# A change to a kernel

A Trainium2 kernel in raw Bass. Each change is traced through the code before it is run; then its result is given, and at the end why.

## The inputs

From the reference program:

~~~python
D_MODEL = 1024
BATCH = 1
SEQ = 256
DEPTH = 2
CHUNK = 64
N_MEM = 256
N_BRANCH = 5
BRANCH_WIDTH = D_MODEL // 2
N_HEADS = 4
HEAD_DIM = BRANCH_WIDTH // N_HEADS
SB_BLOCK = 128
GMLP_BLOCK = 128
GM_GROUPS = 4
CONV_WIDTH = 4
ROPE_BASE = 10000.0
EPS = 1e-6
_first_inputs = first_inputs
_narrow_inputs = first_inputs
XA_HEADS = 4
XA_HD = D_MODEL // XA_HEADS
W_A = D_MODEL
H_A = 8
HD_A = W_A // H_A
CONV_A = 4
C_RG = 8.0
W_B = D_MODEL // 2
POOL_WINDOWS = (2, 4, 8, 16)
G_B = len(POOL_WINDOWS)
HD_B = W_B // G_B
IN_AB = 2 * W_A + W_B
OUT_AB = W_A + W_B
CONV_C = 31
D_FF = 3 * D_MODEL
CONV_F = 3
N_EVEN = (DEPTH + 1) // 2
N_ODD = DEPTH // 2
_drawn_inputs = setup_inputs
def setup_inputs(seed=0):
    out = dict(first_inputs(seed))
    for name, value in second_inputs(seed + 1).items():
        if name != "x":
            out[name + "_2"] = value
    return out
def setup_inputs(seed=0):
    import zlib
    import numpy as np
    out = dict(_drawn_inputs(seed))
    spreads = {}
    factors = {'ab_norm_2': 6.898,
     'a_conv_b_2': 4.79,
     'a_gate_x_b_2': 8.0,
     'a_gate_a_b_2': 8.0,
     'b_group_b_2': 8.0,
     'c_norm_2': 25.709,
     'c_b_pw1_2': 47.451,
     'c_dw_b_2': 36.162,
     'c_ln_g_2': 33.012,
     'c_ln_b_2': 64.0,
     'c_b_pw2_2': 52.904,
     'xa_norm_2': 8.0,
     'xa_mem_norm_2': 8.0,
     'f_norm_2': 4.029,
     'f_dw_b_2': 8.0,
     'final_norm_2': 7.738}
    for name, (base, spread) in spreads.items():
        noise = np.random.default_rng([zlib.crc32(name.encode()), seed]).standard_normal(out[name].shape)
        drawn = base * np.exp(spread * noise) if base else spread * noise
        out[name] = jnp.asarray(drawn.astype(out[name].dtype))
    for name, factor in factors.items():
        out[name] = (out[name] * factor).astype(out[name].dtype)
    return out
~~~

## The kernel

This version passes the check below. Parts that the changes do not touch are left out, as marked.

~~~python
import concourse.bass as bass
import numpy as np
from concourse import mybir
from contextlib import ExitStack
F32 = mybir.dt.float32
F32R = mybir.dt.float32r
I32 = mybir.dt.int32
ACT = mybir.ActivationFunctionType
ALU = mybir.AluOpType
AX = mybir.AxisListType
P = 128
S, D = 256, 1024
NT, KD = S // P, D // P
DEPTH = 2
W = D // 2
H, HD = 4, P
# ... lines 17 to 33 left out
C_ID, C_TRI, C_LKM, C_NB, C_MLN, C_GMM = 0, 128, 256, 640, 1024, 1152
C_DEC, C_INV, C_ONE = 1280, 2304, 2368
# ... lines 36 to 41 left out
    for at, inner, valid, other in ((C_LKM, -1.0, 0.0, -1.0), (C_NB, 0.0, -BIG, 0.0)):
# ... lines 43 to 49 left out
        at = C_DEC + 2 * P * h
# ... lines 51 to 58 left out
class Count:
# ... lines 60 to 66 left out
    def enter(self, stage, restart=False):
        self.now[0] = stage
        if restart:
            self.n = 0
# ... lines 71 to 82 left out
    def at(self, name, stage=None):
        if self.known is None:
            return 1
        return self.known[stage or self.stage, name]
    def has(self, name):
        return self.known is not None and (self.stage, name) in self.known
def build(nc, A, out, known):
    kn = known or [None] * 4
    now = [None]
    PC, SC, VC, GC = (Count(kn[i], now) for i in range(4))
    ctx = ExitStack()
    with ctx:
        def sb(name, shape, dt=F32):
            return ctx.enter_context(nc.sbuf_tensor(name, shape, dt))
        def sem(name):
            return ctx.enter_context(nc.semaphore(name))
        xs = sb("x_tokens", [P, NT, D])
        h_hi = sb("h_hi", [P, KD, S], F32R)
        h_lo = sb("h_lo", [P, KD, S], F32R)
        memT = sb("mem_features", [P, KD, S])
        raw = sb("weights_raw", [P, RAW, 1024])
        w_hi = sb("weights_hi", [P, SPLIT, 1024], F32R)
        w_lo = sb("weights_lo", [P, SPLIT, 1024], F32R)
        arena = sb("arena", [P, 24, 1024])
# ... lines 107 to 112 stand in the diff
        trig = sb("cos_sin", [P, 2, NT, 64])
        pos_i = sb("positions_int", [P, NT], I32)
        pos_f = sb("positions_float", [P, NT])
        bif = sb("gate_biases", [H, 2])
# ... lines 117 to 123 left out
        pe_done, act_done, vec_done, pool_done = (sem(n) for n in ("pe_done", "act_done", "vec_done", "pool_done"))
        raw_full = [sem(f"raw{i}_full") for i in range(RAW)]
        raw_free = [sem(f"raw{i}_free") for i in range(RAW)]
        hi_done = [sem(f"split{i}_hi_done") for i in range(SPLIT)]
        split_full = [sem(f"split{i}_full") for i in range(SPLIT)]
# ... lines 129 to 134 stand in the diff
        def tok(i):
            return arena[:, i, :].rearrange("p (t n) -> p t n", t=NT)
        def tok4(i):
            return arena[:, i, :].rearrange("p (t h n) -> p t h n", t=NT, h=H)
        def feat(i, n=1):
            return sec(i, n).rearrange("p (j s) -> p j s", s=S)
        def con(at, n=P):
            return cst[:, at:at + n]
        ident, ones = con(C_ID), con(C_ONE)
        def two(*names):
            return [(n, i) for n in names for i in range(2)]
        def four(*names):
            return [(n, i) for n in names for i in range(4)]
        GATES = lambda b: two(f"yT{b}") + four(f"gate{b}", f"up{b}")
        ORDER = {
            "pro": four("memT"),
            "L": ([("cols", 0)] + four("hT") + two("sbq", "sbk", "sbv", "sbz", "mk", "mv") + four("sbs")
                  + two("mlq", "mlk") + four("sbw") + two("mlv", "mlo", "mlz") + [("mlif", 0)]
                  + two("sby") + [("mlifT", 0)] + two( "rtq", "rtk", "rtv", "rtz") + [("mle", 0)] + four("mld", "mls")
                  + two("gmu", "gmv") + [("mln", 0)] + two("mly", "gmz") + two("rqT", "rkT") + four("rts")
# ... lines 155 to 166 stand in the diff
        PLACE, BEFORE = {}, {}
        for stage, order in ORDER.items():
            last = {}
# ... lines 170 to 183 left out
        def bank(C, name, i=0):
            return ps[PLACE[C.stage, name, i]]
        def halves(b):
# ... lines 187 to 217 left out
        def rest_units():
            got = []
            def add(split, units):
                got.extend((split, u) for u in units)
# ... lines 222 to 231 stand in the diff
                    if j < 6:
                        square(True, "f_w_up_2", l, j, 6 + j)
                    if j:
                        add(False, singles(dn[:, 4 * j - 4:4 * j, :]))
            def head_weights(name):
                return A[name][0].rearrange("h i j -> i h j")
            square(True, "ab_w_in_2", 0, 2, 3)
            add(False, [head_weights("a_gate_a_w_2"), head_weights("a_gate_x_w_2")])
            square(True, "ab_w_in_2", 0, 0, 1, 4)
# ... lines 241 to 249 stand in the diff
            return got
        KINDS = [sp_ for sp_, _ in layer_units(0)]
# ... lines 252 to 270 left out
        class Units:
            def __init__(self):
                self.l, self.plan = None, RPLAN
            def enter(self, l, plan):
                self.l, self.plan = l, plan
                self.splits = [u for u in plan if u[2] is not None]
# ... lines 277 to 288 left out
        def _(sp):
            sp.dma_start(cst[:, :], A["constants"]).then_inc(const_in, 16)
            sp.dma_start(xs[:, :, :], A["x"][0].rearrange("(t p) d -> p t d", p=P)).then_inc(x_in, 16)
            def load(src, r, l, before):
                kind, n = before
# ... lines 294 to 297 left out
                if l is not None:
                    sp.sem_inc(spare, 1)
                k, m = src.shape[1], src.shape[2]
                dst = raw[:, r, 0:k * m].rearrange("p (k m) -> p k m", k=k)
                if m < 64:
                    with nc.allow_non_contiguous_dma(reason="eight gate columns"):
                        sp.dma_start(dst, src).then_inc(raw_full[r], 16)
                else:
                    sp.dma_start(dst, src).then_inc(raw_full[r], 16)
# ... lines 307 to 316 left out
        def _(pool):
            GC.enter("pro")
            def link(ins, *names):
                ins.then_inc(pool_done, GC(*names))
                pool.wait_ge(pool_done, GC.n)
            def mem_gain(col, dst, c):
                for k in range(KD):
# ... lines 324 to 364 stand in the diff
            at = 0
            for name in ("ab_norm_2", "a_conv_w_2", "a_conv_b_2", "a_gate_x_b_2", "a_gate_a_b_2", "a_lambda_2",
                         "b_group_b_2", "b_scale_2"):
                ap = A[name][0]
# ... lines 369 to 377 left out
            dw = A["c_dw_w_2"][0].rearrange("k (r c) -> (k r) c", c=P)
            put(2, 0, dw[0:124, :])
            put(3, 0, dw[124:248, :])
            for l in range(DEPTH):
                at = 0
                for name in ("xa_norm_2", "xa_mem_norm_2", "f_norm_2", "f_dw_w_2", "f_dw_b_2"):
                    ap = A[name][l]
                    ap = ap.rearrange("k (r c) -> (k r) c", c=P) if len(ap.shape) == 2 else ap.rearrange(r128, c=P)
                    put(4 + l, at, ap)
                    at += ap.shape[0]
# ... lines 388 to 405 stand in the diff
                ins.then_inc(act_done, SC(*names))
                act.wait_ge(act_done, SC.n)
            units = Units()
            def emit(r, use, q, _):
                act.wait_ge(raw_full[r], units.count(16 * LAYER_UNITS // RAW, 16 * use))
                act.wait_ge(split_free[q % SPLIT], units.count(LAYER_SPLIT // SPLIT, q // SPLIT + 1))
                nc.scalar.activation(w_hi[:, q % SPLIT, :], raw[:, r, :], ACT.Copy).then_inc(hi_done[q % SPLIT], 1)
            split = splitter(act, SC, units, emit)
            def filled(name, i=0):
                split(PC.split_at((name, i)), AHEAD, PC.unit_at((name, i)))
                act.wait_ge(pe_done, PC.at((name, i)))
# ... lines 417 to 420 left out
            def copy(dst, name, i, func=ACT.Copy, *marks, view=None, **kw):
                b = filled(name, i)
                link(nc.scalar.activation(dst, (view(b) if view else b[:, :]), func, **kw), ("free", name, i), *marks)
            def rstd(name, n):
                act.wait_ge(vec_done, after_vec(name + ".ms"))
                link(nc.scalar.activation(st[:, 1, 0:n], st[:, 0, 0:n], ACT.Ln))
                link(nc.scalar.activation(st[:, 1, 0:n], st[:, 1, 0:n], ACT.Exp, scale=-0.5), name + ".rstd")
            def sums(src, name):
                for t in range(NT):
                    link(nc.scalar.activation(sec(22), src[:, t, :], ACT.Square, accum_out=st[:, 0, t:t + 1]),
                         *([name + ".ss"] if t else []))
# ... lines 432 to 437 stand in the diff
                        k = 2 * i + j
                        link(nc.scalar.activation(h_hi[:, k, :], b[:, j, :], ACT.Copy, scale=c[:, col + k:col + k + 1]),
                             *(["hT%d" % i] if j else []))
            SC.enter("pro")
            units.enter(None, [])
            act.wait_ge(mem_in, 32)
            act.wait_ge(pool_done, GC.at("eps", "pro"))
# ... lines 445 to 453 left out
            act.wait_ge(pe_done, PC.at("end"))
            act.wait_ge(vec_done, after_vec("end"))
            act.sem_inc(arrived, 1)
            act.wait_ge(arrived, 3)
            act.sem_clear(act_done)
            act.sem_clear(pe_done)
            act.sem_clear(vec_done)
            act.sem_clear(pool_done)
            act.sem_clear(arrived)
            act.sem_inc(go, 1)
            with act.Fori(0, DEPTH) as l:
# ... lines 465 to 467 left out
                act.wait_ge(go, l + 1)
                act.sem_inc(spare, 1)
# ... lines 470 to 536 left out
                def head_norm(name):
                    act.wait_ge(vec_done, after_vec(name + ".cen"))
                    act.wait_ge(pool_done, GC.at("mloz"))
# ... lines 540 to 563 left out
                def gates(b):
# ... lines 565 to 569 left out
                    elif b == 0:
                        act.wait_ge(pool_done, GC.at("mloz"))
# ... lines 572 to 589 left out
                act.wait_ge(act_done, SC.n)
                act.sem_inc(arrived, 1)
            def plain_norm(col, name="h"):
                norm_T(col, cols2, name)
            assert known is None or SC.split == LAYER_SPLIT
            SC.enter("AB", True)
            SC.split = 0
            units.enter(None, RPLAN)
            act.wait_ge(go, DEPTH + 1)
            act.sem_inc(spare, 1)
# ... lines 600 to 610 stand in the diff
            plain_norm(COL_AB)
            for i in range(4):
                b = halves(filled("rec", i))
                for j in range(2):
                    ft = 2 * i + j
# ... lines 616 to 621 stand in the diff
                    for j in range(2):
# ... lines 623 to 628 stand in the diff
            for k in range(KD):
                link(nc.scalar.activation(feat(6, 2)[:, k, :], feat(6, 2)[:, k, :], ACT.Exp, scale=lam[:, 2, k:k + 1]),
# ... lines 631 to 652 stand in the diff
                    b = filled("s", h)
                    for t in range(NT):
                        link(nc.scalar.activation(pr[:, h * 512 + t * S:h * 512 + (t + 1) * S], b[:, t * S:(t + 1) * S], ACT.Exp,
                                                  scale=1.0 / 16, bias=st[:, 4, 2 * h + t:2 * h + t + 1],
# ... lines 657 to 662 left out
            def ffn(l):
                SC.enter(f"F{l}")
                act.wait_ge(vec_done, after_vec("end", f"X{l}"))
                plain_norm(COL_F[l] + 16)
                w0, b0 = COL_F[l] + 24, COL_F[l] + 96
                for j in range(6):
# ... lines 669 to 671 left out
                    for i in range(2):
                        b = halves(filled(f"g{j}", i))
                        for q in range(2):
                            f, ft = 2 * i + q, 4 * j + 2 * i + q
                            link(nc.scalar.activation(c[:, f, :], b[:, q, :], ACT.Identity, scale=cols2[:, w0 + 48 + ft:w0 + 49 + ft],
                                                      bias=cols2[:, b0 + ft:b0 + ft + 1]), f"tap{ft}")
# ... lines 678 to 684 left out
            for i in range(4):
                b = halves(filled("cb", i))
                for j in range(2):
                    ft = 2 * i + j
                    c = COL_C + 16 + ft
                    link(nc.scalar.activation(feat(0, 2)[:, ft, :], b[:, j, :], ACT.Sigmoid, bias=cols2[:, c:c + 1]),
                         *([("free", "cb", i), f"cb{i}"] if j else []))
            w0 = COL_C + 48
            for ft in range(KD):
                act.wait_ge(vec_done, after_vec(f"glu{ft}"))
# ... lines 695 to 700 stand in the diff
            link(nc.scalar.activation(sec(13)[:, 0:S], sec(13)[:, 0:S], ACT.Ln))
            link(nc.scalar.activation(sec(13)[:, 0:S], sec(13)[:, 0:S], ACT.Exp, scale=-0.5), "rstd")
            act.wait_ge(vec_done, after_vec("xhat"))
# ... lines 704 to 714 left out
        def _(dve):
            def link(ins, *names):
                ins.then_inc(vec_done, VC(*names))
                dve.wait_ge(vec_done, VC.n)
            tt, ts, stt = nc.vector.tensor_tensor, nc.vector.tensor_scalar, nc.vector.scalar_tensor_tensor
# ... lines 720 to 725 left out
            def filled(name, i=0):
                split(PC.split_at((name, i)), AHEAD, PC.unit_at((name, i)))
                dve.wait_ge(pe_done, PC.at((name, i)))
                return bank(VC, name, i)
            def after_act(name, stage=None):
                split(SC.split_at(name, stage))
                return SC.at(name, stage)
            def mean_square(name, n, width):
                dve.wait_ge(act_done, after_act(name + ".ss"))
                link(ts(st[:, 0, 0:n], st[:, 0, 0:n], 1.0 / width, EPS, ALU.mult, ALU.add), name + ".ms")
            def low_part(col, c):
                for i in range(4):
                    b = halves(filled("hT", i))
                    dve.wait_ge(act_done, after_act("hT%d" % i))
# ... lines 740 to 743 left out
            def normalise(src, dst, name, mark):
                mean_square(name, NT, D)
                dve.wait_ge(act_done, after_act(name + ".rstd"))
                for t in range(NT):
                    link(ts(dst[:, t, :], src[:, t, :], st[:, 1, t:t + 1], None, ALU.mult), *([mark] if t else []))
# ... lines 749 to 752 left out
            dve.wait_ge(mem_in, 32)
# ... lines 754 to 774 left out
            dve.wait_ge(act_done, after_act("trig"))
            link(ts(pos_f[:, :], pos_f[:, :], 1.0, None, ALU.mult), "end")
            dve.sem_inc(arrived, 1)
            with dve.Fori(0, DEPTH) as l:
# ... lines 779 to 781 left out
                dve.wait_ge(go, l + 1)
                dve.sem_inc(spare, 1)
# ... lines 784 to 786 left out
                for h in range(H):
                    e = sbr[:, h * TRI:(h + 1) * TRI]
                    b = bank(VC, "sbs", h)
                    dve.wait_ge(act_done, after_act(f"sbln{h}"))
                    link(stt(e, b[:, 0:TRI], 0.0, e, ALU.max, ALU.add))
                    link(tt(e, e, con(C_LKM, TRI), ALU.mult), f"sblk{h}")
                for n, (name, s) in enumerate((("mlq", 11), ("mlk", 12))):
                    for i in range(2):
                        b = halves(filled(name, i))
                        for j in range(2):
                            ft = 2 * i + j
                            dve.wait_ge(act_done, after_act(f"{name}.tap{ft | 1}"))
# ... lines 799 to 805 left out
                for h in range(H):
                    e = sbr[:, h * TRI:(h + 1) * TRI]
                    b = filled("sbw", h)
                    link(stt(e, b[:, 0:TRI], 0.0, con(C_NB, TRI), ALU.min, ALU.add), f"sblog{h}", ("free", "sbw", h))
                for t in range(NT):
                    b = filled("sby", t)
# ... lines 812 to 818 stand in the diff
                link(stt(gr[:, 0, :], gr[:, 0, :], 0.0, gr[:, 1, :], ALU.min, ALU.subtract))
                link(ts(gr[:, 1, :], gr[:, 0, :], 0.0, 1.0, ALU.mult, ALU.add))
# ... lines 821 to 826 left out
                for name, s, d in (("rtq", 0, 17), ("rtk", 1, 18)):
                    dve.wait_ge(act_done, after_act(name + "1"))
# ... lines 829 to 839 left out
                for h in range(H):
                    e = mlr[:, h * TRI:(h + 1) * TRI]
                    b = filled("mls", h)
                    dve.wait_ge(act_done, after_act(f"mld{h}"))
                    link(stt(e, b[:, 0:TRI], HD ** -0.5, e, ALU.mult, ALU.mult), f"mlsc{h}", ("free", "mls", h))
                dve.wait_ge(act_done, after_act("mln.abs"))
                link(tt(st[:, 2, :], st[:, 3, :], st[:, 2, :], ALU.max))
                link(nc.vector.reciprocal(st[:, 2, :], st[:, 2, :]))
                def head_norm(name, gate):
# ... lines 849 to 852 left out
                    dve.wait_ge(act_done, after_act(name + ".sq"))
                    link(nc.vector.tensor_reduce(st[:, 6, :], sec(9).rearrange("p (g n) -> p g n", g=8), AX.X, ALU.add))
                    link(ts(st[:, 0, :], st[:, 6, :], 1.0 / HD, EPS, ALU.mult, ALU.add), name + ".ms")
                    dve.wait_ge(act_done, after_act(name + ".rstd"))
# ... lines 857 to 862 left out
                dve.wait_ge(pool_done, GC.at("mloz"))
                head_norm("ml", 10)
                for t in range(NT):
                    dve.wait_ge(act_done, after_act(f"gmv{t}"))
# ... lines 867 to 876 left out
                dve.wait_ge(act_done, after_act("gm.rstd"))
                for t in range(NT):
                    link(ts(tok(20)[:, t, :], tok(20)[:, t, :], st[:, 7, 2 * t:2 * t + 1], st[:, 1, t:t + 1], ALU.subtract, ALU.mult))
                dve.wait_ge(small2_in, (l + 1) * 48)
# ... lines 881 to 888 left out
                dve.wait_ge(act_done, after_act("rtz1"))
# ... lines 890 to 900 left out
                dve.wait_ge(act_done, after_act("gmz1"))
                link(tt(sec(21), sec(21), sec(19), ALU.mult), "gmy")
                dve.wait_ge(act_done, after_act("xae3"))
                link(nc.vector.reciprocal(st[:, 5, :], st[:, 5, :]))
                mg = sec(11, 2).rearrange("p (t n) -> p t n", t=NT)
                def merge(b):
                    g = sec(8 if b % 2 == 0 else 19, 2).rearrange("p (t n) -> p t n", t=NT)
                    dve.wait_ge(act_done, after_act(f"gate{b}"))
# ... lines 909 to 928 left out
                dve.wait_ge(act_done, after_act("post.rstd"))
# ... lines 930 to 933 left out
                dve.sem_inc(arrived, 1)
            assert known is None or VC.split == LAYER_SPLIT
            VC.enter("AB", True)
            VC.split = 0
# ... lines 938 to 945 stand in the diff
            dve.wait_ge(act_done, after_act("lam.ln"))
            link(tt(lam[:, 1, :], lam[:, 1, :], lam[:, 0, :], ALU.add))
# ... lines 948 to 951 left out
            for i in range(4):
                b = halves(filled("rec", i))
                for j in range(2):
                    ft = 2 * i + j
                    dve.wait_ge(act_done, after_act(f"rec.tap{ft | 1}"))
                    for d in range(1, 4):
                        c = COL_AB + 8 + 8 * (3 - d) + ft
# ... lines 959 to 964 stand in the diff
            link(ts(sec(10, 2), sec(8, 2), 1.0, None, ALU.add))
            link(nc.vector.reciprocal(sec(10, 2), sec(10, 2)))
            link(stt(sec(8, 2), sec(8, 2), 2.0, sec(10, 2), ALU.mult, ALU.mult), "mult2")
            dve.wait_ge(act_done, after_act("mult"))
# ... lines 969 to 972 left out
            dve.wait_ge(act_done, after_act("gate"))
            link(tt(sec(10, 2), sec(10, 2), sec(0, 2), ALU.mult), "ya")
            dve.wait_ge(act_done, after_act("pu"))
            src = feat(12)
            for d in range(4):
# ... lines 978 to 984 left out
                src = dst
# ... lines 986 to 1002 left out
            def cross(l):
# ... lines 1004 to 1011 left out
                for h in range(H):
                    dve.wait_ge(act_done, after_act(f"e{h}"))
# ... lines 1014 to 1018 left out
            def ffn(l):
# ... lines 1020 to 1022 left out
                w0 = COL_F[l] + 24
                for j in range(6):
                    c = feat(6 + j % 2)
                    for i in range(2):
                        b = halves(filled(f"g{j}", i))
                        for q in range(2):
                            f, ft = 2 * i + q, 4 * j + 2 * i + q
                            dve.wait_ge(act_done, after_act(f"tap{ft | 1}"))
# ... lines 1031 to 1035 left out
                    dve.wait_ge(act_done, after_act(f"gelu{j}"))
# ... lines 1037 to 1046 left out
            for i in range(4):
                b = halves(filled("ca", i))
                dve.wait_ge(act_done, after_act(f"cb{i}"))
                for j in range(2):
                    ft = 2 * i + j
# ... lines 1052 to 1064 stand in the diff
            link(tt(feat(6, 2), feat(4, 2), bc, ALU.subtract), "cen")
            b = filled("var", 0)
            link(ts(sec(13)[:, 0:S], b[:, 0:S], 1.0 / D, EPS, ALU.mult, ALU.add), ("free", "var", 0), "var")
            dve.wait_ge(act_done, after_act("rstd"))
# ... lines 1069 to 1077 left out
        def _(pe):
# ... lines 1079 to 1082 left out
            def begin(name, i=0):
                before = BEFORE[PC.stage, name, i]
                if before is not None:
                    key = ("free", *before)
                    if SC.has(key):
                        pe.wait_ge(act_done, SC.at(key))
# ... lines 1089 to 1093 left out
            def end(ins, name, i=0):
                ins.then_inc(pe_done, PC((name, i)))
            def give_back():
                while owed:
                    free, n = owed.pop(0)
                    pe.wait_ge(pe_done, n)
                    pe.sem_inc(free, 1)
# ... lines 1101 to 1149 left out
            def project(kind, name, src=None, i0=0):
                (proj_T if kind == "T" else proj_F)(name, src, i0)
# ... lines 1152 to 1167 left out
            def turn(name, i, src, cols_per=2):
                b = halves(begin(name, i))
                for j in range(2):
                    for t in range(NT):
                        ins = nc.tensor.transpose(b[:, j, t * P:(t + 1) * P], src[:, t, (2 * i + j) * P:(2 * i + j + 1) * P], ident)
                end(ins, name, i)
# ... lines 1174 to 1180 left out
            pe.wait_ge(vec_done, VC.at("mem.n"))
# ... lines 1182 to 1184 left out
            for free in raw_free + split_free:
                pe.sem_inc(free, 1)
            pe.wait_ge(pe_done, PC.n)
            PC.marks["pro", "end"] = PC.n
            pe.sem_inc(arrived, 1)
            with pe.Fori(0, DEPTH) as l:
                PC.enter("L", True)
                PC.split = PC.unit = 0
# ... lines 1193 to 1199 stand in the diff
                norm_T()
                project("F", "sbq")
                project("F", "sbk")
                project("T", "sbv")
                project("T", "sbz")
                pe.wait_ge(pool_done, GC.at("mTg"))
                mTg = feat(15, 2)
# ... lines 1207 to 1248 left out
                pe.wait_ge(act_done, SC.at("sbw3"))
                for t in range(NT):
                    mix("sby", t, sbr, tok(2))
                pe.wait_ge(act_done, SC.at("mlif"))
# ... lines 1253 to 1273 left out
                pe.wait_ge(act_done, SC.at("mlk"))
# ... lines 1275 to 1294 left out
                pe.wait_ge(act_done, SC.at("rkT1"))
# ... lines 1296 to 1309 left out
                pe.wait_ge(act_done, SC.at("xaq1"))
# ... lines 1311 to 1322 left out
                def gates(b_, ready):
# ... lines 1324 to 1328 left out
                    pe.wait_ge(act_done, SC.at(f"yT{b_}"))
                    wide(f"up{b_}", feat(23), 0, 1)
                gates(0, "y01")
                for h in range(H):
                    pe.wait_ge(act_done, SC.at(f"xae{h}"))
# ... lines 1334 to 1340 left out
                pe.wait_ge(act_done, SC.at("xap3"))
# ... lines 1342 to 1355 left out
                pe.wait_ge(act_done, SC.at("mgT"))
# ... lines 1357 to 1359 left out
                pe.wait_ge(pe_done, PC.n)
                pe.sem_inc(arrived, 1)
# ... lines 1362 to 1368 left out
            pe.wait_ge(go, DEPTH + 1)
            pe.sem_inc(spare, 1)
            pe.wait_ge(rows2_in, ROWS2)
            for i, tiles in enumerate(([(0, 80, 0), (1, 48, COL_C), (2, 124, COL_C + 48), (3, 124, COL_C + 172), (4, 120, COL_F[0])],
# ... lines 1373 to 1386 stand in the diff
                for i in range(4):
                    pe.wait_ge(vec_done, VC.at(f"xr{i}"))
                    b = halves(begin(name, i))
# ... lines 1390 to 1404 left out
            owed.append((free, PC.n))
            pe.wait_ge(vec_done, VC.at("yb1"))
# ... lines 1407 to 1423 stand in the diff
                        for d in range(2):
                            ins = mm(b[:, t, :], q[:, 2 * h + d, t * P:(t + 1) * P], k[:, 2 * h + d, :], start=d == 0, stop=d == 1)
                    end(ins, "s", h)
                for h in range(H):
                    pe.wait_ge(vec_done, VC.at(f"pn{h}"))
                    b = halves(begin("p", h))
                    for m in range(2):
                        for t in range(NT):
# ... lines 1432 to 1438 stand in the diff
                    for d in range(2):
                        for m in range(2):
# ... lines 1441 to 1444 left out
                pe.wait_ge(act_done, SC.at("oT"))
# ... lines 1446 to 1462 left out
            PC.enter("C")
            norm_T()
# ... lines 1465 to 1470 stand in the diff
                ins = mm(b[:, 0:S], ones, feat(4, 2)[:, k, :], start=k == 0, stop=k == KD - 1)
            end(ins, "mu", 0)
            pe.wait_ge(act_done, SC.at("sq"))
# ... lines 1474 to 1477 left out
            pe.wait_ge(act_done, SC.at("silu"))
# ... lines 1479 to 1485 left out
COL_AB, COL_C, COL_F = 0, 80, (376, 496)
ROWS2 = 25 * 16
# ... lines 1488 to 1493 left out
def kernel(**inputs):
# ... lines 1495 to 1501 left out
    known, before = None, ()
    while known != before:
        before = known
        nc = _bacc.Bacc("TRN2", target_bir_lowering=False, num_devices=1)
        A = {n: nc.dram_tensor(f"in_{n}_dram", arrays[f"in_{n}_dram"].shape,
# ... lines 1507 to 1512 left out
~~~

## The check

Each version is built for the chip and then run in the instruction-level simulator with its race detector on. The run must end, and the outputs must be finite and agree with the reference within bounds. A version can fail by a data race, a semaphore race, a deadlock, NaN or inf, wrong values, a read of memory that it has not written, or a refusal by the build. The simulator fills memory that was never written with NaN and refuses most reads of bytes that still belong to an earlier tile. The race detector takes semaphore waits and drains, with what follows from them, as order. Queue order serves between TensorE's matmuls and transposes, except in the row-tile case below; on another engine it does not order a compute instruction's write after an earlier compute instruction's read, whatever the distance. It also counts as data races, when nothing orders them, two engines on one PSUM bank and 32-partition quadrant, reads included; two matmuls from different row tiles of one tiling mode into one bank and quadrant; and two Pool instructions in which different Q7 cores both read or both write the same 16 partitions, the cores being counted from each operand's start partition. A wait on an engine's compute instruction covers its earlier compute instructions. Most reads of SBUF or PSUM bytes last written under another tensor's name are refused, padding included.

## Change 1, to the kernel above

~~~diff
--- before.py
+++ after.py
@@ -107,6 +107,7 @@
         cst = sb("constants_sb", [P, C_ALL])
         wsT = sb("spatial_weights", [P, 4, P])
         rows = sb("vector_rows", [P, P])
+        rows2 = sb("vector_rows_2", [P, 6 * P])
         cols = sb("vector_columns", [P, 52])
         cols2 = sb("vector_columns_2", [P, 616])
         brow = sb("row_vectors", [P, 2048])
@@ -129,6 +130,7 @@
         split_free = [sem(f"split{i}_free") for i in range(SPLIT)]
         const_in, x_in, mem_in, small_in = sem("const_in"), sem("x_in"), sem("mem_in"), sem("small_in")
         small2_in, rows2_in, out_done = sem("small2_in"), sem("rows2_in"), sem("out_done")
+        rows_in = sem("rows_in")
         arrived, go, spare = sem("layer_arrived"), sem("layer_go"), sem("spare")
         def sec(i, n=1):
             return arena[:, i:i + n, :].rearrange("p a n -> p (a n)")
@@ -155,12 +157,12 @@
                   + [("wsT", 0)] + two("xaq", "xaz", "rty") + four("xas") + two("gmy")
                   + GATES(0) + four("xap") + GATES(1) + two("xay") + GATES(2) + GATES(3) + GATES(4)
                   + four("mgT", "o")),
-            "AB": ([("cols2", i) for i in range(2)] + four("memT", "hT") + four("rec", "ga", "gx") + four("gate")
+            "AB": ([("cols2", i) for i in range(2)] + four("hT", "rec", "memT", "ga", "gx", "gate")
                    + two("pu", "pl") + four("o")),
-            "C": four("hT", "cb", "ca") + two("mu", "var") + four("o"),
+            "C": four("hT", "cb", "ca", "k", "v") + two("mu", "var") + four("o"),
         }
         for s in range(DEPTH):
-            ORDER[f"X{s}"] = four("hT", "q", "k", "v", "s", "p", "oT", "o")
+            ORDER[f"X{s}"] = (four("k", "v") if s == 0 else []) + four("hT", "q", "s", "p", "oT", "o")
             ORDER[f"F{s}"] = (four("hT") + [("o", i) for i in range(4)]
                               + [g for j in range(6) for g in two(f"g{j}", f"u{j}")])
         HELD = {"sbw": "sbs"}
@@ -222,10 +224,12 @@
             def square(split, name, l, *cols):
                 for c in cols:
                     add(split, pairs(half(kmaj(A[name][l]), c)))
+            def memory_units(l):
+                for name in ("xa_wk_2", "xa_wv_2"):
+                    square(False, name, l, 0, 1)
             def cross_units(l):
                 square(True, "xa_wq_2", l, 0, 1)
-                for name in ("xa_wk_2", "xa_wv_2", "xa_wo_2"):
-                    square(False, name, l, 0, 1)
+                square(False, "xa_wo_2", l, 0, 1)
             def ffn_units(l):
                 dn = kmaj(A["f_w_down_2"][l])
                 for j in range(7):
@@ -241,9 +245,11 @@
             add(False, [head_weights("b_group_w_2")])
             for j in range(3):
                 add(False, singles(kmaj(A["ab_w_out_2"][0])[:, 4 * j:4 * j + 4, :]))
+            memory_units(0)
             cross_units(0)
             ffn_units(0)
             square(True, "c_w_pw1_2", 0, 2, 3, 0, 1)
+            memory_units(1)
             square(False, "c_w_pw2_2", 0, 0, 1)
             cross_units(1)
             ffn_units(1)
@@ -324,41 +330,19 @@
                     ins = nc.gpsimd.tensor_scalar(dst[:, k, :], memT[:, k, :], c[:, col + k:col + k + 1], None, ALU.mult)
                 ins.then_inc(pool_done, GC("mTg"))
             nc.gpsimd.memset(epsc[:, :], EPS).then_inc(pool_done, GC("eps"))
-            pool.dma_start(arena[:, 0:2, :], A["mem"][0].rearrange("(t p) d -> p t d", p=P)).then_inc(mem_in, 16)
-            with nc.allow_non_contiguous_dma(reason="one position per partition"):
-                pool.dma_start(pos_i[:, :], A["positions"][0].rearrange("(t p) -> p t", p=P)).then_inc(mem_in, 16)
-            with pool.Fori(0, DEPTH) as l:
-                GC.enter("L", True)
-                r128 = "(r c) -> r c"
-                pool.wait_ge(go, l + 1)
-                pool.sem_inc(spare, 1)
+            r128 = "(r c) -> r c"
+            def load_rows(l):
                 for src, r0, n in ((A["norm_pre"][l].rearrange(r128, c=P), 0, 8),
                                    (A["mem_norm"][l].rearrange(r128, c=P), 8, 8),
                                    (A["conv_q"][l].rearrange("k (r c) -> (k r) c", c=P), 16, 16),
                                    (A["conv_k"][l].rearrange("k (r c) -> (k r) c", c=P), 32, 16),
                                    (A["gm_bs"][l], 48, 4)):
-                    pool.dma_start(rows[r0:r0 + n, :], src).then_inc(small_in, 16)
-                for n, name in enumerate(("b_igate", "b_fgate")):
-                    with nc.allow_non_contiguous_dma(reason="one bias per partition"):
-                        pool.dma_start(bif[:, n:n + 1], A[name][l].rearrange("(h a) -> h a", a=1)).then_inc(small_in, 16)
-                for name, o, n in (("norm_post", 0, D), ("gm_ln_g", D, W), ("gm_ln_b", D + W, W)):
-                    pool.dma_start(brow[:, o:o + n], A[name][l].rearrange("(a n) -> a n", a=1).to_broadcast([P, n])).then_inc(small2_in, 16)
-                pool.wait_ge(act_done, SC.at("cols"))
-                mem_gain(8, feat(15, 2), cols)
-                pool.wait_ge(act_done, SC.at("mlz"))
-                nc.gpsimd.tensor_tensor(sec(10), sec(10), sec(9), ALU.mult).then_inc(pool_done, GC("mloz"))
-                pool.wait_ge(pool_done, GC.n)
-                pool.sem_inc(arrived, 1)
-                pool.wait_ge(arrived, (l + 1) * 4)
-                pool.sem_inc(spare, 1)
-                for s in (pe_done, act_done, vec_done, pool_done):
-                    pool.sem_clear(s)
-                pool.sem_inc(go, 1)
-            GC.enter("AB", True)
-            pool.wait_ge(go, DEPTH + 1)
-            pool.sem_inc(spare, 1)
-            R = lambda t: arena[:, 20, t * P:(t + 1) * P]
-            r128 = "(r c) -> r c"
+                    pool.dma_start(rows[r0:r0 + n, :], src).then_inc(rows_in, 16)
+            pool.dma_start(arena[:, 0:2, :], A["mem"][0].rearrange("(t p) d -> p t d", p=P)).then_inc(mem_in, 16)
+            with nc.allow_non_contiguous_dma(reason="one position per partition"):
+                pool.dma_start(pos_i[:, :], A["positions"][0].rearrange("(t p) -> p t", p=P)).then_inc(mem_in, 16)
+            load_rows(0)
+            R = lambda t: rows2[:, t * P:(t + 1) * P]
             todo = []
             def put(t, r, ap):
                 todo.append((R(t)[r:r + ap.shape[0], :], ap))
@@ -388,18 +372,44 @@
                 assert at == 120
             for dst, src in todo:
                 pool.dma_start(dst, src).then_inc(rows2_in, 16)
-            pool.dma_start(arena[:, 0:2, :], A["mem_2"][0].rearrange("(t p) d -> p t d", p=P)).then_inc(mem_in, 16)
+            assert len(todo) * 16 == ROWS2
+            with pool.Fori(0, DEPTH) as l:
+                GC.enter("L", True)
+                pool.wait_ge(go, l + 1)
+                pool.sem_inc(spare, 1)
+                for n, name in enumerate(("b_igate", "b_fgate")):
+                    with nc.allow_non_contiguous_dma(reason="one bias per partition"):
+                        pool.dma_start(bif[:, n:n + 1], A[name][l].rearrange("(h a) -> h a", a=1)).then_inc(small_in, 16)
+                for name, o, n in (("norm_post", 0, D), ("gm_ln_g", D, W), ("gm_ln_b", D + W, W)):
+                    pool.dma_start(brow[:, o:o + n], A[name][l].rearrange("(a n) -> a n", a=1).to_broadcast([P, n])).then_inc(small2_in, 16)
+                pool.wait_ge(act_done, SC.at("cols"))
+                load_rows(DEPTH - 1)
+                mem_gain(8, feat(15, 2), cols)
+                pool.wait_ge(act_done, SC.at("mlz"))
+                nc.gpsimd.tensor_tensor(sec(10), sec(10), sec(9), ALU.mult).then_inc(pool_done, GC("mloz"))
+                pool.wait_ge(pool_done, GC.n)
+                pool.sem_inc(arrived, 1)
+                pool.wait_ge(arrived, (l + 1) * 4)
+                pool.sem_inc(spare, 1)
+                for s in (pe_done, act_done, vec_done, pool_done):
+                    pool.sem_clear(s)
+                pool.sem_inc(go, 1)
+            GC.enter("AB", True)
+            pool.wait_ge(go, DEPTH + 1)
+            pool.sem_inc(spare, 1)
+            pool.dma_start(arena[:, 18:20, :], A["mem_2"][0].rearrange("(t p) d -> p t d", p=P)).then_inc(mem_in, 16)
             pool.dma_start(brow[:, 0:D], A["c_b_pw2_2"].to_broadcast([P, D])).then_inc(mem_in, 16)
             pool.dma_start(brow[:, D:2 * D], A["final_norm_2"].rearrange("(a d) -> a d", a=1).to_broadcast([P, D]))\
                 .then_inc(mem_in, 16)
             pool.dma_start(sec(17), A["windows"]).then_inc(mem_in, 16)
-            assert len(todo) * 16 == ROWS2
             for l in range(DEPTH):
                 GC.enter(f"X{l}")
-                pool.wait_ge(vec_done, VC.at("end", "AB" if l == 0 else "C"))
-                pool.wait_ge(act_done, SC.at("end", "AB" if l == 0 else "C"))
-                pool.wait_ge(pe_done, PC.at("end", "AB" if l == 0 else "C"))
-                mem_gain(COL_F[l] + 8, feat(12, 2), cols2)
+                if l == 0:
+                    pool.wait_ge(vec_done, VC.at("mem.n", "AB"))
+                    pool.wait_ge(act_done, SC.at("memT", "AB"))
+                else:
+                    pool.wait_ge(pe_done, PC.at("end", "X0"))
+                mem_gain(COL_F[l] + 8, feat(18, 2), cols2)
         @block.scalar
         def _(act):
             def link(ins, *names):
@@ -432,6 +442,8 @@
             def norm_T(col, c, name="h"):
                 sums(xs, name)
                 rstd(name, NT)
+                gains(col, c)
+            def gains(col, c):
                 for i in range(4):
                     b = halves(filled("hT", i))
                     for j in range(2):
@@ -600,11 +612,6 @@
             for i, (c, n) in enumerate(((0, COL_F[1]), (COL_F[1], 120))):
                 b = filled("cols2", i)
                 link(nc.scalar.activation(cols2[:, c:c + n], b[:, 0:n], ACT.Copy), ("free", "cols2", i), f"cols2{i}")
-            act.wait_ge(mem_in, 6 * 16)
-            sums(arena[:, 0:2, :], "mem")
-            rstd("mem", NT)
-            for i in range(4):
-                copy(memT[:, 2 * i:2 * i + 2, :], "memT", i, ACT.Copy, *(["memT"] if i == 3 else []), view=halves)
             link(nc.scalar.activation(lam[:, 0, :], cols2[:, COL_AB + 64:COL_AB + 72], ACT.Abs))
             link(nc.scalar.activation(lam[:, 0, :], lam[:, 0, :], ACT.Exp, scale=-1.0))
             link(nc.scalar.activation(lam[:, 0, :], lam[:, 0, :], ACT.Ln, bias=1.0), "lam.ln")
@@ -616,6 +623,11 @@
                     link(nc.scalar.activation(feat(2, 2)[:, ft, :], b[:, j, :], ACT.Identity,
                                               scale=cols2[:, COL_AB + 8 + 24 + ft:COL_AB + 8 + 25 + ft],
                                               bias=cols2[:, COL_AB + 40 + ft:COL_AB + 41 + ft]), f"rec.tap{ft}")
+            act.wait_ge(mem_in, 6 * 16)
+            sums(arena[:, 18:20, :], "mem")
+            rstd("mem", NT)
+            for i in range(4):
+                copy(memT[:, 2 * i:2 * i + 2, :], "memT", i, ACT.Copy, *(["memT"] if i == 3 else []), view=halves)
             for name, s, c in (("ga", 6, COL_AB + 56), ("gx", 4, COL_AB + 48)):
                 for i in range(4):
                     b = halves(filled(name, i))
@@ -623,6 +635,8 @@
                         ft = 2 * i + j
                         link(nc.scalar.activation(feat(s, 2)[:, ft, :], b[:, j, :], ACT.Sigmoid, bias=cols2[:, c + ft:c + ft + 1]),
                              *([("free", name, i), f"{name}{i}"] if j else []))
+            for i in range(4):
+                copy(feat(0, 2)[:, 2 * i:2 * i + 2, :], "gate", i, ACT.Gelu_apprx_tanh, *(["gate"] if i == 3 else []), view=halves)
             act.wait_ge(vec_done, after_vec("lam"))
             for k in range(KD):
                 link(nc.scalar.activation(feat(8, 2)[:, k, :], feat(6, 2)[:, k, :], ACT.Tanh, scale=lam[:, 3, k:k + 1]))
@@ -631,22 +645,28 @@
                      *(["a"] if k == KD - 1 else []))
             act.wait_ge(vec_done, after_vec("mult2"))
             link(nc.scalar.activation(sec(8, 2), sec(8, 2), ACT.Sqrt), "mult")
-            for i in range(4):
-                copy(feat(0, 2)[:, 2 * i:2 * i + 2, :], "gate", i, ACT.Gelu_apprx_tanh, *(["gate"] if i == 3 else []), view=halves)
             for i in range(2):
                 copy(feat(12)[:, 2 * i:2 * i + 2, :], "pu", i, ACT.Copy, *(["pu"] if i else []), view=halves)
             link(nc.scalar.activation(epsc[:, :], epsc[:, :], ACT.Copy), "end")
+            def keys_values():
+                for i in range(4):
+                    copy(feat(14, 2)[:, 2 * i:2 * i + 2, :], "k", i, ACT.Copy, view=halves)
+                v = sec(16, 2).rearrange("p (t n) -> p t n", t=NT)
+                for i in range(4):
+                    n, t = divmod(i, 2)
+                    copy(v[:, t, n * 512:(n + 1) * 512], "v", i, ACT.Copy)
             def cross(l):
                 SC.enter(f"X{l}")
                 act.wait_ge(vec_done, after_vec("end", "AB" if l == 0 else "C"))
-                plain_norm(COL_F[l])
-                for name, s in (("q", 0), ("k", 2)):
-                    for i in range(4):
-                        copy(feat(s, 2)[:, 2 * i:2 * i + 2, :], name, i, ACT.Copy, *([name] if i == 3 else []), view=halves)
-                v = sec(4, 2).rearrange("p (t n) -> p t n", t=NT)
+                if l == 0:
+                    sums(xs, "h")
+                    rstd("h", NT)
+                    keys_values()
+                    gains(COL_F[l], cols2)
+                else:
+                    plain_norm(COL_F[l])
                 for i in range(4):
-                    n, t = divmod(i, 2)
-                    copy(v[:, t, n * 512:(n + 1) * 512], "v", i, ACT.Copy, *(["v"] if i == 3 else []))
+                    copy(feat(0, 2)[:, 2 * i:2 * i + 2, :], "q", i, ACT.Copy, *(["q"] if i == 3 else []), view=halves)
                 pr = sec(6, 2)
                 for h in range(H):
                     act.wait_ge(vec_done, after_vec(f"max{h}"))
@@ -695,6 +715,7 @@
                 link(nc.scalar.activation(feat(4, 2)[:, ft, :], feat(2, 2)[:, ft, :], ACT.Identity,
                                           scale=cols2[:, w0 + 240 + ft:w0 + 241 + ft], bias=cols2[:, COL_C + 24 + ft:COL_C + 25 + ft]),
                      f"tap{ft}")
+            keys_values()
             act.wait_ge(vec_done, after_vec("cen"))
             link(nc.scalar.activation(sec(8, 2), sec(6, 2), ACT.Square), "sq")
             act.wait_ge(vec_done, after_vec("var"))
@@ -812,7 +833,7 @@
                     dve.wait_ge(act_done, after_act(f"sbz{t}"))
                     link(tt(tok(3)[:, t, :], b[:, :], tok(3)[:, t, :], ALU.mult), ("free", "sby", t), f"y0{t}")
                 b = filled("mlifT")
-                dve.wait_ge(small_in, (l + 1) * (7 * 16))
+                dve.wait_ge(small_in, (l + 1) * (2 * 16))
                 link(ts(gr[:, 0, :], b[0:H, S:2 * S], bif[:, 1:2], None, ALU.add), "mlf")
                 link(ts(gr[:, 2, :], b[0:H, 0:S], bif[:, 0:1], None, ALU.add), ("free", "mlifT", 0))
                 dve.wait_ge(act_done, after_act("mlf.ln"))
@@ -938,8 +959,6 @@
             units.enter(None, RPLAN)
             dve.wait_ge(go, DEPTH + 1)
             dve.sem_inc(spare, 1)
-            dve.wait_ge(mem_in, 6 * 16)
-            normalise(arena[:, 0:2, :], arena[:, 2:4, :], "mem", "mem.n")
             lc = cols2[:, COL_AB + 64:COL_AB + 72]
             dve.wait_ge(act_done, after_act("cols20"))
             link(ts(lam[:, 1, :], lc, -1.0, 0.0, ALU.mult, ALU.max))
@@ -959,6 +978,8 @@
                         y = feat(2, 2)[:, ft, d:S]
                         link(stt(y, b[:, j, 0:S - d], cols2[:, c:c + 1], y, ALU.mult, ALU.add),
                              *([("free", "rec", i), f"xr{i}"] if d == 3 and j == 1 else []))
+            dve.wait_ge(mem_in, 6 * 16)
+            normalise(arena[:, 18:20, :], arena[:, 20:22, :], "mem", "mem.n")
             dve.wait_ge(act_done, after_act("gx3"))
             link(tt(sec(4, 2), sec(4, 2), sec(2, 2), ALU.mult))
             dve.wait_ge(act_done, after_act("a"))
@@ -1052,13 +1073,16 @@
                     link(stt(feat(2, 2)[:, ft, :], b[:, j, :], cols2[:, COL_C + 8 + ft:COL_C + 9 + ft], feat(0, 2)[:, ft, :],
                              ALU.add, ALU.mult), f"glu{ft}", *([("free", "ca", i)] if j else []))
             w0 = COL_C + 48
-            for ft in range(KD):
-                dve.wait_ge(act_done, after_act(f"tap{ft}"))
+            for pair in range(KD // 2):
+                dve.wait_ge(act_done, after_act(f"tap{2 * pair + 1}"))
                 for d in range(1, 31):
-                    c = w0 + 8 * (30 - d) + ft
-                    y = feat(4, 2)[:, ft, d:S]
-                    link(stt(y, feat(2, 2)[:, ft, 0:S - d], cols2[:, c:c + 1], y, ALU.mult, ALU.add),
-                         *([f"dw{ft}"] if d == 30 else []))
+                    for ft in (2 * pair, 2 * pair + 1):
+                        c = w0 + 8 * (30 - d) + ft
+                        y = feat(4, 2)[:, ft, d:S]
+                        stt(y, feat(2, 2)[:, ft, 0:S - d], cols2[:, c:c + 1], y, ALU.mult, ALU.add)\
+                            .then_inc(vec_done, VC(*([f"dw{ft}"] if d == 30 else [])))
+                        dve.wait_ge(vec_done, VC.n - 1)
+            dve.wait_ge(vec_done, VC.n)
             b = filled("mu", 0)
             link(ts(sec(13)[:, 0:S], b[:, 0:S], 1.0 / D, None, ALU.mult), ("free", "mu", 0))
             bc = sec(13)[:, 0:S].unsqueeze(1).to_broadcast([P, KD, S])
@@ -1193,7 +1217,7 @@
                 units.enter(l, LPLAN)
                 pe.wait_ge(go, l + 1)
                 pe.sem_inc(spare, 1)
-                pe.wait_ge(small_in, (l + 1) * (7 * 16))
+                pe.wait_ge(rows_in, (l + 1) * (5 * 16))
                 pe.sem_inc(spare, 1)
                 b = begin("cols")
                 end(nc.tensor.transpose(b[:, 0:52], rows[0:52, :], ident[0:52, 0:52]), "cols")
@@ -1373,14 +1397,14 @@
                                        [(5, 120, 0)])):
                 b = begin("cols2", i)
                 for t_, n, c in tiles:
-                    ins = nc.tensor.transpose(b[:, c:c + n], arena[0:n, 20, t_ * P:(t_ + 1) * P], ident[0:n, 0:n])
+                    ins = nc.tensor.transpose(b[:, c:c + n], rows2[0:n, t_ * P:(t_ + 1) * P], ident[0:n, 0:n])
                 end(ins, "cols2", i)
-            pe.wait_ge(vec_done, VC.at("mem.n"))
-            for i in range(4):
-                turn("memT", i, arena[:, 2:4, :])
             norm_T()
             project("F", "rec", i0=0)
             project("F", "rec", i0=2)
+            pe.wait_ge(vec_done, VC.at("mem.n"))
+            for i in range(4):
+                turn("memT", i, arena[:, 20:22, :])
             for name in ("ga", "gx"):
                 (w,), free = unit(8, P)
                 give_back()
@@ -1407,17 +1431,21 @@
             for j, src in enumerate((feat(10), feat(11), feat(15))):
                 wide("o", src, j, 3)
             finish()
+            def keys_values(l):
+                pe.wait_ge(pool_done, GC.at("mTg", f"X{l}"))
+                for kind, name in ("F", "k"), ("T", "v"):
+                    for i0 in (0, 2):
+                        project(kind, name, feat(18, 2), i0)
             def cross(l):
                 PC.enter(f"X{l}")
+                if l == 0:
+                    pe.wait_ge(vec_done, VC.at("end", "AB"))
+                    keys_values(0)
                 norm_T()
                 project("F", "q", i0=0)
                 project("F", "q", i0=2)
-                pe.wait_ge(pool_done, GC.at("mTg"))
-                for kind, name in ("F", "k"), ("T", "v"):
-                    for i0 in (0, 2):
-                        project(kind, name, feat(12, 2), i0)
-                q, k = feat(0, 2), feat(2, 2)
-                pe.wait_ge(act_done, SC.at("k"))
+                q, k = feat(0, 2), feat(14, 2)
+                pe.wait_ge(act_done, SC.at("q"))
                 for h in range(H):
                     b = halves(begin("s", h))
                     for t in range(NT):
@@ -1432,7 +1460,7 @@
                             o = h * 512 + t * S + m * P
                             ins = nc.tensor.transpose(b[:, m, t * P:(t + 1) * P], sec(6, 2)[:, o:o + P], ident)
                     end(ins, "p", h)
-                v = sec(4, 2).rearrange("p (t n) -> p t n", t=NT)
+                v = sec(16, 2).rearrange("p (t n) -> p t n", t=NT)
                 for h in range(H):
                     pe.wait_ge(act_done, SC.at(f"pT{h}"))
                     b = halves(begin("oT", h))
@@ -1465,6 +1493,7 @@
             for name in ("cb", "ca"):
                 for i0 in (0, 2):
                     project("F", name, i0=i0)
+            keys_values(1)
             b = begin("mu", 0)
             for k in range(KD):
                 pe.wait_ge(vec_done, VC.at(f"dw{k}"))
~~~

### Trace

1. The hunks, in order.
 - A new SBUF tensor `rows2`, [128, 768] fp32, and a new semaphore `rows_in`.
 - PSUM orders: in AB, memT moves behind rec. C gains k and v. X0 starts with k and v, and X1 loses them.
 - Weight units: `memory_units(0)` goes before `cross_units(0)`, and `memory_units(1)` sits between pw1 and pw2.
 - Pool: `load_rows(0)` and the 25 `todo` DMAs move to the prologue. `load_rows(DEPTH - 1)` sits inside the loop. mem_2 goes to arena 18:20, and `mem_gain` writes `feat(18, 2)` under new waits.
 - ACT: `gains` is split off, the mem work follows rec, the gate copies precede tanh, and `keys_values` writes sections 14 to 17.
 - DVE: `small_in` counts 32 per layer, mem normalise goes to 20:22, and the 31-tap convolution is interleaved in pairs.
 - PE: waits on `rows_in`, reads `rows2`, turns memT after rec, and has `keys_values(l)`.

2. Does `rows` get overwritten too soon? The prologue issues five DMAs, so `rows_in` reaches 80, and PE at l=0 waits for 1*80. PE transposes rows[0:52], ACT copies the result, and Pool waits `SC.at("cols")` before `load_rows(1)`. ACT's copy follows PE's transpose, so the overwrite is ordered after the read. At l=1 PE waits for 160, which needs all ten DMAs. The third set starts only after cols of l=1, so no increment beyond 160 can meet that wait. Its two writes to the same rows are ordered by the same chain. It ends at 240 with layer 1's bytes again, and no printed line reads `rows` later. Closed by `pool.wait_ge(act_done, SC.at("cols"))`.

3. `small_in` now gets two DMAs per layer: 32, then 64. DVE waits (l+1)*32. `bif` is rewritten only after `go` = l+1, behind the four arrivals. The count is right.

4. `rows2`: tiles 0 to 5 fill 6*128 columns. PE waits `rows2_in` at ROWS2 = 400 = 25*16, and the assertion checks the number. The transposes read `rows2[0:n, ...]` with n = 80, 48, 124, 124, 120, 120, the counts used before, and `put` writes under the same name. Nothing else owns this tensor, so the prologue issue cannot meet layer traffic. It adds 3 KiB per partition. RAW and SPLIT are left out, so the total cannot be formed.

5. mem_2 in AB. The DMA to 18:20 follows `go` at DEPTH+1, after every engine arrived. `mem_in` totals 32 + 64 = 96, the 6*16 that ACT and DVE wait for. DVE normalises into 20:22. Could PE still be reading a normalised h there? Its destination is in a left-out line. DVE reaches this point after `filled("rec", 3)`, and PE issues rec after `norm_T()`, so those reads are over even if the destination is 20:22. If it were 18:20 the answer would differ, and that line is not shown.

6. Do the three engines cycle around mem? ACT finishes the rec taps, sums mem, and waits mem.ms. DVE finishes rec, waits mem.ss, and gives mem.ms. ACT gives mem.rstd, DVE gives mem.n, and PE turns memT. PE has issued all of rec before waiting mem.n, so no edge returns. `st[:, 0, 0:2]` is rewritten by ACT after its earlier wait on h.ms. `st[:, 1, ...]` is rewritten after mem.ms, which follows DVE's h normalise. No cycle and no hazard here.

7. The gate copies now precede "a". PE's gate needs split weights, whose low part needs DVE. Is DVE stuck waiting for "a" meanwhile? `after_act` first runs `split(SC.split_at(name, stage))`, and ACT's count at "a" now includes the splits emitted at `filled("gate")`. DVE therefore emits the matching low parts before it waits. Section 0:2 no longer holds mem, and DVE reads it after "gate". "lam" precedes rec on DVE, so moving ACT's wait for it later adds nothing. Closed.

8. Pool's gain for X0. It writes 18:20 while AB still runs. `VC.at("mem.n", "AB")` covers DVE's reads of 18:20. `SC.at("memT", "AB")` covers ACT's sums there, the write of memT, and the earlier cols2 writes. The operands are SBUF, legal for Pool. For X1 it waits `PC.at("end", "X0")`, after PE's reads of 18:20 in X0. Whether that mark exists depends on the tail of PE's `cross`, which is left out.

9. X0 on PE. `keys_values(0)` waits DVE's AB end, so the AB `o` banks are consumed. ACT's gate and pu reads precede DVE's waits on those marks. The eight tiles k0..3 and v0..3 match eight banks if placement is cyclic, and ACT frees each in `copy`. ACT gives h.ss and h.rstd before `keys_values`, so DVE's normalise is not held. hT on PE then waits only for banks ACT frees. ACT's write of section 15 comes after PE's k, itself after PE's `wide("o", feat(15))`. Its write of section 17 follows DVE's AB end, where windows was last read. `SC.at("q")` covers the earlier k copies in X0 and C, and `pT{h}` covers v.

10. Unit order against consumption: AB out, k/v 0, q 0, wo 0, ffn 0, pw1 (2, 3, 0, 1), k/v 1, pw2, q 1. PE takes cb, ca, `keys_values(1)`, then the mu, var and o work. They match, and the number of units is unchanged.

11. C for a cycle. With cyclic placement hT is 0-3, cb 4-7, ca 0-3, k 4-7, v 0-3, mu 4. cb is freed by ACT, ca by DVE at glu. ACT runs its taps after glu, then drains k and v. PE reaches k without needing dw, since the dw waits come inside mu. DVE's last dw needs only taps. mu needs k0 freed, and ACT's wait for "cen" comes after `keys_values()`. No cycle. PE's wait for the X1 gain rests on Pool, which waits only for X0. Other users of sections 14 to 19 in F0 and C are partly left out. The printed ones (0 to 9, 13 and 22) are disjoint from them.

12. The paired convolution. Pair 0: number instruction (d=1, ft=0) as n and (d=1, ft=1) as n+1. After issuing n+1 the queue waits for n, so (d=2, ft=0), number n+2, starts with n complete. Its only dependence is n. A middle trip, d=15, has the same spacing. At d=30 the two carry dw0 and dw1. The next pair touches ft 2 and 3, so an instruction still in flight shares no written bytes. The in-flight pair writes disjoint `feat(4, 2)[:, ft, d:S]`. Can n+1's increment satisfy the wait for n early? VectorE is strict FIFO per the Trainium skill's PSUM page, and a wait on an instruction covers its earlier ones. After pair 3, `dve.wait_ge(vec_done, VC.n)` closes the last, before cen reads. The skill's VectorE page warns that its drain does not make a read after write safe, but here the semaphore stands between dependent instructions. Both SBUF tensor inputs start at partition 0, so its hang case does not apply.

13. Weighing. No printed line shows a fault. The riskiest new access is Pool's write of 18:20 during AB, closed by the `mem.n` and `memT` waits. The next is the convolution with one instruction in flight, closed by `VC.n - 1` and distance two. What remains rests on left-out lines: the section of the normalised h, the end mark of X0, and SBUF space. The forecast is that the version passes.

Verdict before the run: it passes the check (chance of passing: 82 in 100).

### Result

The version passed the check.

## Why change 1 passed

A near version failed with a data race:

~~~text
PsumBankConflict: PSUM bank conflict (core 0): PE WRITE(bank0) and the earlier DVE READ(bank0) both use PSUM bank 0, partitions 0-31, and nothing orders them: the earlier instruction is DVE instruction #728 and engine PE is only synchronized with DVE instructions through #725.
Prior Instruction I-5059 : DVE TensorTensor wait:S[pe_done]>=33 out=[dt.float32@x_tokens_set+512:[[2048, 128], [1, 512]]] in=[dt.float32@bank0_set:[[512, 128], [1, 512]], dt.float32@x_tokens_set+512:[[2048, 128], [1, 512]]] op=AluOpType.add  update:S[vec_done]++1
[cut]
~~~

From that version to this one:

~~~diff
--- before.py
+++ after.py
@@ -1440,4 +1440,5 @@
                 PC.enter(f"X{l}")
                 if l == 0:
+                    pe.wait_ge(vec_done, VC.at("end", "AB"))
                     keys_values(0)
                 norm_T()
~~~

The change moves X0's key/value projections ahead of `norm_T()`. Pool's mark `mTg` for X0 waits only for `mem.n` and `memT` of AB, so it can arrive while DVE is still adding AB's `o` results to the tokens. The line that keeps the order is `pe.wait_ge(vec_done, VC.at("end", "AB"))` before `keys_values(0)`.

The near version lacks that line. Its DVE instruction #728 reads bank0 and adds into `x_tokens` at +512 after `pe_done` reaches 33, while PE writes bank0 knowing DVE only through #725. With cyclic banks AB holds 34 tiles: 2 `cols2`, 24 from `hT` to `gate`, 4 `pu`/`pl`, 4 `o`. The third `o` is the 33rd tile, in bank 0. If X0 starts its banks again, which the left-out placement lines would show, the PE write is likely the first `k` tile; the message does not name it.

A per-tile free wait evidently does not cover this crossing of stages; the lines that would show why are left out. The rule is the checker's: two engines on one PSUM bank and quadrant need an order, reads included. The Trainium skill's PSUM page says such a collision raises an error on hardware.

The trace in hindsight. The forecast was right. Step 9 decided it: "`keys_values(0)` waits DVE's AB end, so the AB `o` banks are consumed" is exactly the protection that the near version lacks. Step 13 ranked Pool's write of 18:20 as the riskiest access; the near run exercised the bank reuse instead.

The cyclic placement assumed in steps 9 and 11 fits the message, since the 33rd AB tile falls in bank 0. Steps 4, 5, 8 and 13 left SBUF space, the section of the normalised h and X0's end mark to lines left out; the pass settles all three for the checker. Step 7 on `lam`, and step 9 on the last read of windows, also rest partly on such lines.

To carry over. When matmuls move ahead of the step that used to wait for the previous stage, check that each PSUM bank they reuse has had its last read by the other engine ordered before them, and do not count on a ready mark that tracks only the matmul's SBUF input.
